# One transformer layer with sparse attention and thirty-two routed experts

A Trainium2 kernel in raw Bass, and a series of changes to it. Each change is traced through the code, then its result is given.

The kernel computes one layer over 512 tokens: two attention branches, one of them under a top-k index, their gated merge, 32 routed experts and a gated projection. Weights travel as numbered halves: the sync engine's `load` fills a raw buffer, Act's `split_high` copies the high part into a `w_hi` slot, DVE's `split_low` writes the remainder into `w_lo`, and PE multiplies both parts. The counts `hi_done`, `lo_done` and `half_started` identify a half only because each half raises each of them once, in order. The experts run as `expert(0)`, a loop of 15 trips over `expert(1, i)` and `expert(2, i)`, and `expert(NE - 1)`. PSUM banks pass between PE and the reading engines through the per-bank counts `bank_filled` and `bank_drained`.

## The inputs

The reference program's inputs, by name, type and shape:

~~~text
x: float32 [1, 512, 1024]
p: float32 [1, 1, 512, 256]
g_attn: float32 [1, 1024]
w_in: float32 [1, 1024, 5704]
w_br_a: float32 [1, 512, 1024]
w_br_b: float32 [1, 512, 1024]
w_out: float32 [1, 1024, 1024]
g_ffn: float32 [1, 1024]
w_grp: float32 [1, 1024, 4]
b_grp: float32 [1, 4]
w_rt: float32 [1, 1024, 32]
b_rt: float32 [1, 32]
w_gate: float32 [1, 32, 1024, 512]
w_up: float32 [1, 32, 1024, 512]
w_down: float32 [1, 32, 512, 1024]
g_ple: float32 [1, 1024]
w_ple_gate: float32 [1, 1024, 1024]
w_ple_proj: float32 [1, 256, 1024]
g_final: float32 [1024]
~~~

## The kernel

This version passes the check below. Parts that the changes do not touch are left out, as marked.

~~~python
import numpy as np
import concourse.bass as bass
from concourse import mybir
ALU = mybir.AluOpType
ACT = mybir.ActivationFunctionType
AX = mybir.AxisListType
F32 = mybir.dt.float32
I32 = mybir.dt.int32
F32R = mybir.dt.float32r
P = 128
S = 512
D = 1024
NT = S // P
KD = D // P
HD = 64
NH = 8
AW = NH * HD
ROT = HD // 4
HALF = ROT // 2
THETA = 500000.0
DSA_TOPK = min(256, S // 4)
NG, EPG = 4, 8
NE = NG * EPG
FE = 512
PLE = 256
EPS = 1e-6
NEG = -1.0e30
MARK = -3.0e38
CH = NT
HALF_W = 2048
RAW, RAW_E = 4, 6
SPLIT, SPLIT_E = 3, 4
AHEAD = 2
FIRST = 64
NOVER = 4 * S // (P + 1)
OOB = 1 << 20
IN_OFF = dict(qa=0, ka=AW, va=2 * AW, qb=3 * AW, kb=4 * AW, vb=5 * AW, iq=6 * AW,
              ix=7 * AW, ga=7 * AW + HD + NH, gb=7 * AW + HD + NH + D)
CONST_COLS = {}
# ... lines 40 to 45 left out
NCONST = _at
def constants():
    c = np.zeros((P, NCONST), np.float32)
    def put(name, value):
        a, b = CONST_COLS[name]
        c[:, a:b] = np.asarray(value, np.float32).reshape(P, b - a)
# ... lines 52 to 114 left out
def back_steps():
    st = [("ple_proj", n, 0) for n in range(2)]
    st += [("norm", "ple", 0)] + [("turn", "h3", c) for c in range(KD)]
    st += [("ple_gate", n, i) for n in range(2) for i in range(2)]
    st += [("norm", "final", 0)]
    return st
FRONT, BACK = front_steps(), back_steps()
WEIGHTS = ("z", "gate_a", "gate_b", "branch_a", "branch_b", "out", "ple_gate", "ple_proj")
N_EXP = 6 * NE
HALVES = [s for s in FRONT if s[0] in WEIGHTS]
N_FRONT = len(HALVES)
TAIL = [s for s in BACK if s[0] in WEIGHTS]
HALF_OF = {s: n for n, s in enumerate(HALVES)}
HALF_OF.update({s: N_FRONT + N_EXP + n for n, s in enumerate(TAIL)})
N_ALL = N_FRONT + N_EXP + len(TAIL)
LAST_OF = {"z": 1, "gate_a": 1, "gate_b": 1, "branch_a": 0, "branch_b": 0, "out": 1, "ple_gate": 1, "ple_proj": 0}
def last_half(s):
    return s[2] == (0 if s[1] == "ix" else LAST_OF[s[0]])
def place_banks():
# ... lines 134 to 170 left out
BANK = place_banks()
GATES = [(s[0], s[1], t) for s in FRONT + BACK if s[0] in ("gate_a", "gate_b", "ple_gate") and s[2] for t in range(NT)]
BRANCHES = [(s[0], s[1], t) for s in FRONT + BACK if s[0] in ("branch_a", "branch_b", "ple_proj") for t in range(NT)]
ROPES = ["iq", "ix", "qa", "ka", "qb", "kb"]
STAGE = {name: n % 2 for n, name in enumerate(ROPES)}
SPLIT_TURNS = ("h", "oa", "ob", "merged", "h2", "h3", "p")
ROW_TURNS = ("h", "merged", "h2", "h3")
def tile_and_half(a, i):
    return (i % NT, i // NT) if a == "merged" else (i // 2, i % 2)
def raw_turn(n):
    if n < N_FRONT:
        return n % RAW, 0, n // RAW + 1
    m = n - N_FRONT
    if m < N_EXP:
        k = m % RAW_E
        return ((N_FRONT + k) % RAW if k < RAW else k), 1, m // RAW_E + 1
    return raw_turn(N_FRONT + (m - N_EXP) % RAW)[0], 2, (m - N_EXP) // RAW + 1
def raw_before(n):
    if n < N_FRONT + RAW:
        return n - RAW
    m = n - N_FRONT
    if m < N_EXP:
        return n - RAW_E
    return N_FRONT + N_EXP - RAW_E + m - N_EXP if m < N_EXP + RAW else n - RAW
def split_slot(n):
    if n < N_FRONT:
        return n % SPLIT
    m = n - N_FRONT
    if m < N_EXP:
        return (N_FRONT + m % SPLIT_E) % SPLIT if m % SPLIT_E < SPLIT else SPLIT
    return split_slot(N_FRONT + (m - N_EXP) % SPLIT)
def split_before(n):
    if n < N_FRONT + SPLIT:
        return n - SPLIT
    m = n - N_FRONT
    if m < N_EXP:
        return n - SPLIT_E
    return N_FRONT + N_EXP - SPLIT_E + m - N_EXP if m < N_EXP + SPLIT else n - SPLIT
assert N_EXP % RAW_E == 0 and N_EXP % SPLIT_E == 0 and 12 % RAW_E == 0 and 12 % SPLIT_E == 0
def layer_kernel(nc, x, p, g_attn, w_in, w_br_a, w_br_b, w_out, g_ffn, w_grp, b_grp, w_rt, b_rt,
                 w_gate, w_up, w_down, g_ple, w_ple_gate, w_ple_proj, g_final, const, out):
    K = 1024
# ... lines 213 to 221 left out
    def sb(name, region, shape, dt=F32, skip=0):
        return nc.alloc_sbuf_tensor_at(name, shape, dt, offset=start[region] + skip)
    misc_at = [0]
    def tiny(name, shape, dt=F32):
        n = 4 * int(np.prod(shape[1:]))
        at = misc_at[0]
        misc_at[0] += (n + 31) // 32 * 32
        assert misc_at[0] <= size["misc"], name
        return nc.alloc_sbuf_tensor_at(name, shape, dt, offset=start["misc"] + at)
    def sem(name):
        return nc.alloc_semaphore(name)
# ... lines 233 to 297 left out
    def score(t):
        return work[:, score_at[t]:score_at[t] + (t + 1) * P]
# ... lines 300 to 310 left out
    def c(name):
        a, b = CONST_COLS[name]
        return cst[:, a:b]
    def c4(name, k):
        return c(name).rearrange("p (t k) -> p t k", k=k)
    ident = c("ident")
    psum = nc.alloc_psum_tensor("psum", [P, 8, S], F32)
    bank = [psum[:, b, :] for b in range(8)]
    h2_d = nc.dram_tensor("h2_rows", [S, D], F32, kind="Internal").ap()
    pairs_d = nc.dram_tensor("pair_rows", [2 * S, D], F32, kind="Internal").ap()
    table_d = nc.dram_tensor("slot_table", [P * NE * CH, 4], I32, kind="Internal").ap()
# ... lines 322 to 354 left out
    def claim(pe, step):
        b, n = BANK[step]
        if n > 1:
            pe.wait_ge(bank_drained[b], n - 1)
        return bank[b]
    def filled(eng, step):
        b, n = BANK[step]
        eng.wait_ge(bank_filled[b], n)
        return bank[b]
    def drained(eng, step):
        b, n = BANK[step]
        eng.wait_ge(bank_drained[b], n)
    def tile_of(s, t):
        return (s[0], s[1], "tile", t)
    def half_view(buf, n, k):
        w = HD + NH if n == HALF_OF[("z", "ix", 0)] else HALF_W // 4
        return buf[:, 0:k * w].rearrange("p (k n) -> p k n", k=k)
    def tiles_in(s):
        return KD if s[1] == "ix" else PLE // P if s[0] == "ple_proj" else 4
    def columns_of(n):
        if n == HALF_OF[("z", "ix", 0)]:
            return KD * (HD + NH)
        return HALF_W // 2 if n in (HALF_OF[("ple_proj", 0, 0)], HALF_OF[("ple_proj", 1, 0)]) else HALF_W
    def x_turns(n_rows):
        return psum[:, 0:2, :].rearrange("p b (k s) -> p (b k) s", k=4)[:, :, 0:n_rows]
    def h_turns(n_rows):
        return bank[4].rearrange("p (k s) -> p k s", k=FE // P)[:, :, 0:n_rows]
    def split_high(act, n, i=0):
        b, group, turns = raw_turn(n)
        act.wait_ge(raw_loaded[group][b], 16 * turns + 16 * (12 // RAW_E) * i)
        if split_before(n) == N_FRONT - 1:
            filled(act, ("out", 1, "tile", NT - 1))
        elif split_before(n) >= (0 if n < N_FRONT + SPLIT else N_FRONT):
            act.wait_ge(half_started, split_before(n) + 2 + 12 * i)
        elif n >= N_FRONT:
            for t in range(NT):
                filled(act, ("branch_b", 1, "tile", t))
        w = columns_of(n)
        act.copy(w_hi_at[split_slot(n)][:, 0:w], raw_at[b][:, 0:w]).then_inc(hi_done, 1)
    def split_low(dve, n, i=0):
        dve.wait_ge(hi_done, n + 1 + 12 * i)
        w, k = columns_of(n), split_slot(n)
        dve.tensor_tensor(w_lo_at[k][:, 0:w], raw_at[raw_turn(n)[0]][:, 0:w], w_hi_at[k][:, 0:w].bitcast(F32),
                          ALU.subtract).then_inc(lo_done, 1)
    def xt_view(v, b, n_rows):
        return v[:, b * KD * n_rows:(b + 1) * KD * n_rows].rearrange("p (k s) -> p k s", k=KD)
    EXPERT_HALVES = ("up0", "up1", "gate0", "gate1", "down0", "down1")
    LAST_HALVES = ("up0", "up1", "down0", "down1")
    OVER_HALVES = ("gate0", "gate1", "up0", "up1", "down0", "down1")
    BASE_E = N_FRONT + 2
    def wait_for(eng, sem_, value):
        if not isinstance(value, int) or value > 0:
            eng.wait_ge(sem_, value)
    def unit(u):
        return u // NT, u % NT
    BR = {"a": 0, "b": 1}
    NU = NH * NT
# ... lines 412 to 414 left out
    def _(sp):
# ... lines 416 to 418 left out
        def load(n, src, i=0):
            before = raw_before(n)
            if before >= (0 if n < N_FRONT + RAW else N_FRONT):
                sp.wait_ge(lo_done, before + 1 + 12 * i)
                if not isinstance(i, int):
                    sp.sem_inc(sp_steps, 1)
            elif n >= N_FRONT:
                sp.wait_ge(logits_t, 1)
            w = columns_of(n)
            k = src.shape[1]
            b, group, _ = raw_turn(n)
            sp.dma_start(raw_at[b][:, 0:w].rearrange("p (k n) -> p k n", k=k), src).then_inc(raw_loaded[group][b], 16)
        def source(s):
# ... lines 432 to 441 left out
            return by_rows(w[0])[:, k * i:k * (i + 1), a * 512:(a + 1) * 512]
        sp.dma_start(stage_tok[:, 0], x_v[:, 0]).then_inc(x_in[0], 16)
        sp.dma_start(gain[:], g_attn[0:1, :].partition_broadcast(P)).then_inc(gain_in, 16)
        sp.dma_start(cst[:, 0:P], const[:, 0:P]).then_inc(ident_in, 16)
        for t in range(1, NT):
            sp.dma_start(stage_tok[:, t], x_v[:, t]).then_inc(x_in[t], 16)
        for n, s in enumerate(HALVES):
            load(n, source(s))
            if n == 1:
                sp.dma_start(cst[:, P:], const[:, P:]).then_inc(const_in, 16)
        views = {"gate": w_gate[0].rearrange("e (p k) f -> e p k f", p=P),
                 "up": w_up[0].rearrange("e (p k) f -> e p k f", p=P),
                 "down": w_down[0].rearrange("e (k p) d -> e p k d", p=P)}
        def expert_source(name, e):
            what, h = name[:-1], int(name[-1])
            v = views[what][e]
            return v[:, :, h * 512:(h + 1) * 512] if what == "down" else v[:, 4 * h:4 * h + 4, :]
        def load_expert(e0, i=0):
            e = e0 + 2 * i
            names = EXPERT_HALVES if e0 != NE - 1 else LAST_HALVES
            for r, name in enumerate(names):
                load(BASE_E + 6 * e0 + r, expert_source(name, e + 1 if name.startswith("gate") else e), i)
        load(N_FRONT, expert_source("gate0", 0))
        load(N_FRONT + 1, expert_source("gate1", 0))
        load_expert(0)
        with sp.Fori(0, NE // 2 - 1) as i:
            load_expert(1, i)
            load_expert(2, i)
        load_expert(NE - 1)
        sp.wait_ge(over_list, 1)
        n_over = sp.value_load(over[0:1, 16:17], min_val=0, max_val=NOVER)
        with sp.If(n_over > 0):
            with sp.Fori(0, NOVER) as i:
                with sp.If(i < n_over):
                    sp.wait_ge(lo_done, N_FRONT + N_EXP)
                    code = sp.value_load(over[0:1, bass.ds(i, 1)], min_val=0, max_val=NE * CH - 1)
                    e = sp.snap(code // CH, min_val=0, max_val=NE - 1)
                    for r, name in enumerate(OVER_HALVES):
                        if r >= RAW:
                            sp.wait_ge(ov["lo"], 6 * i + (r - RAW + 1))
                            sp.sem_inc(sp_steps, 1)
# ... lines 483 to 500 left out
        for t in range(NT):
            sp.wait_ge(normed, 3 * NT + 1 + t)
            sp.dma_start(out_v[:, t], stage_tok[:, t]).then_inc(out_done, 16)
        sp.wait_ge(out_done, 16 * NT)
    @block.tensor
    def _(pe):
        def transposes(step, views):
            ps = claim(pe, step)
            for n, v in enumerate(views):
                mm = pe.transpose(ps[0:v.shape[1], n * P:(n + 1) * P], v, ident)
            mm.then_inc(bank_filled[BANK[step][0]], 1)
        def product(ps, pairs):
            for n, (a, b) in enumerate(pairs):
                mm = pe.matmul(ps, a, b, start=(n == 0), stop=(n == len(pairs) - 1))
            return mm
        def three(ps, left, right, first, last):
            ops = [(left[0], right[0]), (left[1], right[0]), (left[0], right[1])]
            mms = [pe.matmul(ps, a, b, start=first and n == 0, stop=last and n == 2) for n, (a, b) in enumerate(ops)]
            return mms[0], mms[2]
# ... lines 520 to 536 left out
        def front_step(s):
# ... lines 538 to 540 left out
            if kind == "turn":
                if s == ("turn", "h", 0):
                    pe.wait_ge(ident_in, 16)
                if a in ("h", "h2", "h3"):
                    pe.wait_ge(normed, NT * ("h", "h2", "h3").index(a) + tile_and_half(a, i)[0] + 1)
                elif a in ROPES and i == 0:
                    pe.wait_ge(roped, ROPES.index(a) + 1)
                elif a == "oa" and i == 0:
                    drained(pe, ("pv", "a", NU - 1))
# ... lines 550 to 582 left out
            elif kind == "ix_back":
                pe.wait_ge(ix_t, 2)
                ps, w = claim(pe, s), HD + NH
                for t in range(NT):
                    mm = pe.transpose(ps[:, t * w:(t + 1) * w], small[0:w, 5, t * P:(t + 1) * P], ident[0:w, 0:w])
                mm.then_inc(bank_filled[BANK[s][0]], 1)
            elif kind == "rel":
                t, h = a, i
# ... lines 591 to 596 left out
                pe.matmul(ps[:, 0:(t + 1) * P], iqt[lo:lo + HD, h // 2, t * P:(t + 1) * P],
                          ikt[lo:lo + HD, 0:(t + 1) * P], start=True, stop=True
                          ).then_inc(bank_filled[BANK[s][0]], 1)
            elif kind == "scores":
                h, t = unit(i)
# ... lines 602 to 607 left out
                pe.matmul(ps[:, 0:(t + 1) * P], qt[lo:lo + HD, h // 2, t * P:(t + 1) * P],
                          kt_[lo:lo + HD, h // 2, 0:(t + 1) * P], start=True, stop=True
                          ).then_inc(bank_filled[BANK[s][0]], 1)
            elif kind == "turn_p":
                h, t = unit(i)
                pe.wait_ge(exp_done, NU * BR[a] + i + 1)
                transposes(s, [small[:, 2 + i % 2, j * P:(j + 1) * P] for j in range(t + 1)])
            elif kind == "pv":
# ... lines 616 to 621 left out
                mm = product(ps[:, 0:HD], [(small[:, 4 + i % 2, j * P:(j + 1) * P], v_sb[:, j, h * HD:(h + 1) * HD])
                                           for j in range(t + 1)])
                mm.then_inc(bank_filled[BANK[s][0]], 1)
            elif kind in ("gate_a", "gate_b"):
                half_product(s, (act_hi, act_lo), 4 * i)
# ... lines 627 to 637 left out
            elif kind == "router":
# ... lines 639 to 642 left out
                for k in range(KD):
                    _, mm = three(bank[1][0:w, :], (wr_hi[:, k, :], wr_lo[:, k, :]), (act_hi[:, k, :], act_lo[:, k, :]),
                                  k == 0, k == KD - 1)
                mm.then_inc(logits_t, 1)
                pe.wait_ge(logits_t, 2)
                ps = claim(pe, s)
                for t in range(NT):
                    mm = pe.transpose(ps[:, t * w:(t + 1) * w], small[0:w, 5, t * P:(t + 1) * P], ident[0:w, 0:w])
                mm.then_inc(bank_filled[BANK[s][0]], 1)
            elif kind == "ple_gate":
                if (a, i) == (0, 0):
# ... lines 654 to 672 left out
        pe.wait_ge(member_f, 1)
        pe.matmul(bank[3][:, 0:1], c("before"), over_f[:, 0:1], start=True, stop=True).then_inc(list_done, 1)
        pe.wait_ge(member_f, 2)
        pe.matmul(bank[4][0:1, 0:16], c("code"), over_f[:, 8:24], start=True, stop=True)
        pe.matmul(bank[5][0:1, 0:1], c("ones")[:, 0:1], over_f[:, 0:1], start=True, stop=True).then_inc(list_done, 1)
        def turn_rows(b, done, n_rows=FIRST):
            pe.sem_inc(pe_steps, 1)
            for k in range(KD):
                mm = pe.transpose(x_turns(n_rows)[:, k, :], xg[0:n_rows, b, k:D:KD], ident[0:n_rows, 0:n_rows])
            mm.then_inc(done, 1)
        def turn_hidden(done, n_rows=FIRST):
            pe.sem_inc(pe_steps, 1)
            for k in range(FE // P):
                mm = pe.transpose(h_turns(n_rows)[:, k, :], small[0:n_rows, 1, k * P:(k + 1) * P],
                                  ident[0:n_rows, 0:n_rows])
            mm.then_inc(done, 1)
# ... lines 689 to 704 left out
        def half_at(name, n, b, i=0):
            pe.wait_ge(lo_done, n + 1 + 12 * i)
            return expert_half(name, b, split_slot(n), half_started)
# ... lines 708 to 712 left out
        half_at("gate1", N_FRONT + 1, 0).then_inc(gate_done, 1)
        def expert(e0, i=0):
            e, b, n = e0 + 2 * i, e0 % 2, BASE_E + 6 * e0
            more = e0 != NE - 1
            wait_for(pe, hid_done, e)
            half_at("up0", n, b, i)
            if more:
                pe.wait_ge(gathered, 16 * e + 32)
                pe.wait_ge(xt_done, e + 1)
                turn_rows(1 - b, x_turned)
            half_at("up1", n + 1, b, i).then_inc(up_done, 1)
            if more:
                pe.wait_ge(xt_done, e + 2)
                pe.wait_ge(silu_done, e + 1)
                half_at("gate0", n + 2, 1 - b, i)
            pe.wait_ge(hid_done, e + 1)
            wait_for(pe, ht_done, e)
            turn_hidden(hid_turned)
            if more:
                half_at("gate1", n + 3, 1 - b, i).then_inc(gate_done, 1)
                n += 2
            pe.wait_ge(ht_done, e + 1)
            wait_for(pe, y_done, e)
            half_at("down0", n + 2, b, i)
            half_at("down1", n + 3, b, i).then_inc(down_done, 1)
# ... lines 738 to 743 left out
        with pe.If(n_over > 0):
            with pe.Fori(0, NOVER) as i:
                with pe.If(i < n_over):
# ... lines 747 to 751 left out
                        if name == "down0":
                            pe.wait_ge(ov["hid"], i + 1)
                            turn_hidden(ov["hid_turned"], P)
                            pe.wait_ge(ov["ht"], i + 1)
                        pe.wait_ge(ov["lo"], 6 * i + r + 1)
                        mm = expert_half(name, 0, r % SPLIT, ov["started"], P)
                        if r % 2:
                            mm.then_inc(ov[name[:-1]], 1)
                    pe.wait_ge(ov["y"], i + 1)
                    pe.sem_inc(ov["pe_end"], 1)
        pe.wait_ge(y_done, NE)
        for s in BACK:
            front_step(s)
    @block.scalar
    def _(act):
        def square(n, t, junk):
            if n == 0:
                act.wait_ge(x_in[t], 16)
            if n:
                act.wait_ge(normed, NT * (n - 1) + t + 1)
            if n == 1:
                for m in range(2):
                    drained(act, ("out", m, "tile", t))
            if n == 2:
                act.wait_ge(pairs_added, t + 1)
            if n == 3:
                act.wait_ge(ple_added, NT + t + 1)
            if n and t == 0:
                before = {1: "merged", 2: "h2", 3: "h3"}[n]
                for k in range(KD):
                    filled(act, ("turn", before, k))
            act.activation(junk[:, t], (stage_tok if n == 0 else xres)[:, t], ACT.Square, accum_out=stat[:, t:t + 1]
                           ).then_inc(sumsq, 1)
        def square_root(n, t):
            act.wait_ge(sumsq, NT * n + t + 1)
            act.activation(stat[:, 4 + t:5 + t], stat[:, t:t + 1], ACT.Sqrt, scale=1.0 / D, bias=eps[:, 0:1]
                           ).then_inc(root, 1)
        def step(s):
            kind, a, i = s
            if kind in WEIGHTS and HALF_OF[s] + AHEAD < N_ALL:
                split_high(act, HALF_OF[s] + AHEAD)
            if kind == "norm":
                n = {"ffn": 1, "ple": 2, "final": 3}[a]
                for t in range(NT):
                    if n == 3 and t < NT - 1:
                        square_root(n, t)
                        continue
                    square(n, t, stage_tok)
                    square_root(n, t)
                return
            if kind == "turn":
                ps = filled(act, s)
                b = BANK[s][0]
                if a in SPLIT_TURNS:
                    if a in ROW_TURNS:
                        ps = ps.rearrange("p (k s) -> p k s", k=4)
                    act.copy(turn_dst(s)[0], ps).then_inc(turn_hi, 1)
                else:
                    act.copy(turn_dst(s), ps).then_inc(bank_drained[b], 1)
            elif kind == "z":
                if not last_half(s):
                    return
                if a == "ix":
                    act.wait_ge(ix_t, 1)
                    act.copy(small[0:HD + NH, 5, :], bank[7][0:HD + NH, :]).then_inc(ix_t, 1)
                    return
                if a in ROPES and ROPES.index(a) >= 2:
                    prev = ROPES[ROPES.index(a) - 2]
                    for cc in range(1 if prev == "ix" else NT):
                        filled(act, ("turn", prev, cc))
                for t in range(NT):
                    tile = tile_of(s, t)
                    ps, b = filled(act, tile), BANK[tile][0]
                    if a in ("va", "vb"):
                        act.copy(v_sb[:, t, :], ps[:]).then_inc(bank_drained[b], 1)
                    else:
                        act.copy(stage_z[:, STAGE[a], t, :], ps[:]).then_inc(bank_drained[b], 1)
            elif kind == "ix_back":
                v = filled(act, s)[:, 0:NT * (HD + NH)].rearrange("p (t k) -> p t k", t=NT)
                act.copy(stage_z[:, 1, :, 0:HD], v[:, :, 0:HD])
                act.copy(stage_z[:, 1, :, HD:2 * HD], v[:, :, 0:HD])
                act.activation(iws[:], v[:, :, HD:HD + NH], ACT.Copy, scale=float(np.float32(NH ** -0.5))
                               ).then_inc(bank_drained[BANK[s][0]], 1)
            elif kind == "router":
                act.wait_ge(logits_t, 1)
                act.copy(small[0:NG + NE, 5, :], bank[1][0:NG + NE, :]).then_inc(logits_t, 1)
            elif kind in ("gate_a", "gate_b", "ple_gate"):
                if not last_half(s):
                    return
                for t in range(NT):
                    ps, b = filled(act, tile_of(s, t)), BANK[tile_of(s, t)][0]
                    if (kind, a) == ("ple_gate", 1):
                        act.wait_ge(ple_added, t + 1)
                    elif GATES.index((kind, a, t)) >= NT:
                        kk, aa, tt = BRANCHES[GATES.index((kind, a, t)) - NT]
                        drained(act, (kk, aa, "tile", tt))
                    act.activation(small[:, t, :], ps[:], ACT.Sigmoid).then_inc(bank_drained[b], 1)
                    if (kind, a) == ("ple_gate", 1) and t:
                        square(3, t - 1, stage_tok)
            elif kind == "ple_proj" and a == 1:
                for n in range(2):
                    for t in range(NT):
                        ps, b = filled(act, (kind, n, "tile", t)), BANK[(kind, n, "tile", t)][0]
                        filled(act, (kind, 1, "tile", NT - 1))
                        act.copy(proj_sb[:, n, t, :], ps).then_inc(bank_drained[b], 1)
            elif kind == "rel":
                n = (a - 1) * NH + i
                ps = filled(act, s)
                b = BANK[s][0]
                if n >= 2:
                    act.wait_ge(acc_done, n - 1)
                act.activation(small[:, n % 2, 0:(a + 1) * P], ps[:, 0:(a + 1) * P], ACT.Relu, scale=HD ** -0.5
                               ).then_inc(bank_drained[b], 1)
            elif kind == "scores":
                h, t = unit(i)
                n = NU * BR[a] + i
                drained(act, s)
                if i >= 2:
                    filled(act, ("turn_p", a, i - 2))
                act.activation(small[:, 2 + i % 2, 0:(t + 1) * P], small[:, i % 2, 0:(t + 1) * P], ACT.Exp,
                               bias=nm[:, i % 4:i % 4 + 1], scale=-1.0, accum_out=rs[:, i % 4:i % 4 + 1]
                               ).then_inc(exp_done, 1)
            elif kind == "turn_p":
# ... lines 875 to 879 left out
                if i >= 2:
                    filled(act, ("pv", a, i - 2))
                act.copy(small[:, 4 + i % 2, 0:(t + 1) * P], ps[:, 0:(t + 1) * P]).then_inc(bank_drained[b], 1)
        act.wait_ge(eps_set, 1)
        for t in range(NT):
            square(0, t, junk0)
            square_root(0, t)
        act.dma_start(br[:, 0:NG], b_grp[0:1, :].partition_broadcast(P)).then_inc(small_in, 16)
        act.dma_start(br[:, NG:NG + NE], b_rt[0:1, :].partition_broadcast(P)).then_inc(small_in, 16)
        for s in FRONT:
            if s == ("turn", "oa", 0):
                act.wait_ge(normed, NT)
                act.dma_start(gain[:], g_ffn[0:1, :].partition_broadcast(P)).then_inc(gain_in, 16)
            if s == ("scores", "a", 0):
                filled(act, ("rel", NT - 1, NH - 1))
                act.dma_start(wr[:, :, 0:NG], w_grp[0].rearrange("(k p) n -> p k n", p=P)).then_inc(small_in, 16)
                act.dma_start(wr[:, :, NG:NG + NE], w_rt[0].rearrange("(k p) n -> p k n", p=P)).then_inc(small_in, 16)
            if s == ("turn", "oa", 0):
                act.wait_ge(small_in, 64)
                act.copy(wr_hi[:], wr[:]).then_inc(wr_split, 1)
            if s == ("out", 0, 0):
                for t in range(NT):
# ... lines 902 to 914 left out
        act.wait_ge(normed, 2 * NT)
        act.dma_start(h2_d.rearrange("(t p) d -> p t d", p=P), stage_tok).then_inc(h2_out, 16)
        act.dma_start(gain[:], g_ple[0:1, :].partition_broadcast(P)).then_inc(gain_in, 16)
        act.wait_ge(fill_ready, 1)
# ... lines 919 to 926 left out
        act.activation(rs_small[:, 3 * NT:4 * NT], rs_small[:, 2 * NT:3 * NT], ACT.Exp).then_inc(gexp_done, 1)
        act.wait_ge(table_written, 16 * 2 * NT)
        act.dma_start(table[:, 0:NE * CH, :].rearrange("p n w -> p (n w)"), table_d.rearrange("(p n) w -> p (n w)", p=P)
                      ).then_inc(table_in, 16)
        def rows_high(b, done, n_rows=FIRST):
            act.copy(xt_view(xt_hi, b, n_rows), x_turns(n_rows)).then_inc(done, 1)
        def silu(done, n_rows=FIRST):
            act.activation(small[0:n_rows, 0, :], bank[2][0:n_rows, :], ACT.Silu).then_inc(done, 1)
        def hidden_high(done, n_rows=FIRST):
            act.copy(ht_hi[:, :, 0:n_rows], h_turns(n_rows)).then_inc(done, 1)
        def weigh(b, done, n_rows=FIRST):
            act.activation(y_sb[0:n_rows, b], psum[0:n_rows, 5:7, :].rearrange("p b s -> p (b s)"), ACT.Copy,
                           scale=pair_of[0:n_rows, b, 2:3].bitcast(F32)).then_inc(done, 1)
        act.wait_ge(x_turned, 1)
        rows_high(0, xt_hi_done)
        act.wait_ge(gate_done, 1)
        silu(silu_done)
        def expert(e0, i=0):
            e, b, n = e0 + 2 * i, e0 % 2, BASE_E + 6 * e0
            more = e0 != NE - 1
            split_high(act, n + 2, i)
            if more:
                act.wait_ge(x_turned, e + 2)
                wait_for(act, up_done, e)
                rows_high(1 - b, xt_hi_done)
            split_high(act, n + 3, i)
            if more:
                split_high(act, n + 4, i)
            act.wait_ge(hid_turned, e + 1)
            wait_for(act, down_done, e)
            hidden_high(ht_hi_done)
            if more:
                split_high(act, n + 5, i)
                if e0 + 2 < NE:
                    split_high(act, n + 6, i)
                act.wait_ge(gate_done, e + 2)
                act.wait_ge(hid_done, e + 1)
                silu(silu_done)
                split_high(act, n + 7, i)
            act.wait_ge(down_done, e + 1)
            wait_for(act, scattered, 16 * e)
            act.wait_ge(pairs_set, e + 1)
            weigh(b, y_done)
        expert(0)
        with act.Fori(0, NE // 2 - 1) as i:
            expert(1, i)
            expert(2, i)
        expert(NE - 1)
        act.wait_ge(over_list, 1)
        n_over = act.value_load(over[0:1, 16:17], min_val=0, max_val=NOVER)
        with act.If(n_over > 0):
            with act.Fori(0, NOVER) as i:
                with act.If(i < n_over):
                    act.wait_ge(ov["turned"], i + 1)
                    rows_high(0, ov["xt_hi"], P)
                    for r, name in enumerate(OVER_HALVES):
# ... lines 983 to 988 left out
                        else:
                            act.wait_ge(half_started, N_FRONT + N_EXP)
                            act.wait_ge(down_done, NE)
                        act.copy(w_hi[:, r % SPLIT, :], raw[:, r % RAW, :]).then_inc(ov["hi"], 1)
                    act.wait_ge(ov["hid_turned"], i + 1)
                    hidden_high(ov["ht_hi"], P)
# ... lines 995 to 1007 left out
    def _(dve):
        chain = [0]
        def link(ins):
            chain[0] += 1
            ins.then_inc(dve_chain, 1)
            dve.wait_ge(dve_chain, chain[0])
# ... lines 1014 to 1026 left out
        def step(s):
# ... lines 1028 to 1050 left out
            if kind == "turn":
# ... lines 1052 to 1058 left out
                ps = bank[b].rearrange("p (k s) -> p k s", k=4) if a in ROW_TURNS else bank[b]
                dve.tensor_tensor(lo, ps, hi.bitcast(F32), ALU.subtract).then_inc(bank_drained[b], 1)
            elif kind == "rel":
                t, h = a, i
# ... lines 1063 to 1074 left out
            elif kind == "scores":
# ... lines 1076 to 1082 left out
                dve.tensor_tensor_reduce(out=small[:, i % 2, 0:w], in0=ps[:, 0:w], in1=bias, scale=-HD ** -0.5,
                                         scalar=3.0e38, op0=ALU.add, op1=ALU.min, accum_out=nm[:, i % 4:i % 4 + 1]
                                         ).then_inc(bank_drained[b], 1)
            elif kind == "turn_p":
                if not i % 2:
# ... lines 1088 to 1090 left out
                if i >= 2:
                    filled(dve, ("pv", a, i - 2))
                dve.tensor_copy(small[:, 4 + i % 2, 0:(t + 1) * P], ps[:, 0:(t + 1) * P]).then_inc(bank_drained[b], 1)
            elif kind == "pv":
                h, t = unit(i)
                link(dve.reciprocal(ri[:, i % 4:i % 4 + 1], rs[:, i % 4:i % 4 + 1]))
                ps = filled(dve, s)
                dve.tensor_scalar(o_sb[a][:, t, h * HD:(h + 1) * HD], ps[:, 0:HD], ri[:, i % 4:i % 4 + 1], None, ALU.mult
                                  ).then_inc(bank_drained[b], 1)
            elif kind in ("branch_a", "branch_b"):
                gate = "gate_" + kind[-1]
                for t in range(NT):
# ... lines 1103 to 1106 left out
                    if kind == "branch_a":
                        dve.tensor_tensor(dst, small[:, t, :], ps[:], ALU.mult).then_inc(bank_drained[b], 1)
                    else:
                        tmp = small[:, 4 + t % 2, :]
                        dve.tensor_tensor(tmp, small[:, t, :], ps[:], ALU.mult).then_inc(bank_drained[b], 1)
                        drained(dve, tile)
                        drained(dve, ("branch_a", a, "tile", t))
                        dve.tensor_tensor(dst, dst, tmp, ALU.add).then_inc(merged_done, 1)
            elif kind == "out":
                if not last_half(s):
                    return
                for t in range(NT):
# ... lines 1119 to 1121 left out
                    dst = xres[:, t, a * 512:(a + 1) * 512]
                    dve.tensor_tensor(dst, dst, ps[:], ALU.add).then_inc(bank_drained[b], 1)
                    if a and t:
                        norm(1, xres, t - 1)
            elif kind == "ple_gate":
                if not last_half(s):
                    return
                for t in range(NT):
# ... lines 1130 to 1132 left out
                    dst = xres[:, t, a * 512:(a + 1) * 512]
                    dve.tensor_tensor(dst, dst, small[:, t, :], ALU.add).then_inc(ple_added, 1)
        n_turned = [0]
        def topk_round(r):
            if r == 0:
                dve.wait_ge(acc_done, (NT - 1) * NH)
            for t in range(1, NT):
                if r:
                    dve.wait_ge(mark_done, (NT - 1) * (r - 1) + t)
                dve.max(m8[:, t, :], score(t)).then_inc(max_done, 1)
            for t in range(1, NT):
                dve.wait_ge(max_done, (NT - 1) * r + t)
                dve.match_replace(score(t), m8[:, t, :], score(t), MARK).then_inc(mark_done, 1)
        def select():
            for t in range(1, NT):
                dve.wait_ge(mark_done, (NT - 1) * (DSA_TOPK // 8 - 1) + t)
                dve.tensor_scalar(score(t), score(t), 0.9 * MARK, NEG, ALU.is_gt, ALU.mult).then_inc(selected, 1)
            dve.wait_ge(selected, NT - 1)
        def route():
            def small_col(n):
                return rs_small[:, n * NT:(n + 1) * NT]
            def spread(v, k):
                return v.unsqueeze(2).to_broadcast([P, NT, k])
            def first_largest(dst, src, top, desc, k, tmp):
                link(dve.tensor_reduce(top, src, AX.X, ALU.max))
                link(dve.tensor_tensor(tmp, src, spread(top, k), ALU.is_equal))
                link(dve.tensor_tensor(tmp, tmp, desc, ALU.mult))
                link(dve.tensor_reduce(small_col(9), tmp, AX.X, ALU.max))
                link(dve.tensor_tensor(dst, tmp, spread(small_col(9), k), ALU.is_equal))
            def block_(n, k=NE):
                return rt[:, n * NT * NE:n * NT * NE + NT * k].rearrange("p (t k) -> p t k", t=NT)
# ... lines 1164 to 1168 left out
            dve.tensor_tensor(logits, ps[:, 0:NT * (NG + NE)].rearrange("p (t k) -> p t k", t=NT),
                              br[:].unsqueeze(1).to_broadcast([P, NT, NG + NE]), ALU.add).then_inc(bank_drained[r_], 1)
            drained(dve, ("router", 0, 0))
            first_largest(group, logits[:, :, 0:NG], gmax, c4("desc_group", NG), NG, block_(7, NG))
# ... lines 1173 to 1217 left out
            dve.wait_ge(count_done, 1)
            dve.tensor_tensor(over_f[:, 0:1], bank[2][:, 0:1], c("limit"), ALU.is_gt).then_inc(member_f, 1)
            dve.wait_ge(list_done, 1)
            link(dve.tensor_copy(over_f[:, 1:2], bank[3][:, 0:1]))
            dve.tensor_scalar(over_f[:, 8:24], c("places"), over_f[:, 1:2], over_f[:, 0:1], ALU.is_equal, ALU.mult
                              ).then_inc(member_f, 1)
            dve.wait_ge(list_done, 2)
            link(dve.tensor_copy(over[0:1, 0:16], bank[4][0:1, 0:16]))
            dve.tensor_copy(over[0:1, 16:17], bank[5][0:1, 0:1]).then_inc(over_list, 1)
        dve.memset(eps[:], EPS).then_inc(eps_set, 1)
        dve.memset(table[:], OOB).then_inc(fill_ready, 1)
        dve.memset(rows[:], 0).then_inc(fill_ready, 1)
        norm(0, stage_tok, 0)
        for s in FRONT:
            if s == ("turn", "oa", 0):
                dve.wait_ge(wr_split, 1)
                dve.tensor_tensor(wr_lo[:], wr[:], wr_hi[:].bitcast(F32), ALU.subtract).then_inc(wr_split, 1)
            if s == ("router", 0, 0):
                split_low(dve, N_FRONT + 2)
                split_low(dve, N_FRONT + 3)
            step(s)
            if s in (("turn", "h", 3), ("turn", "h", KD - 1)):
                split_low(dve, 0 if s[2] == 3 else 1)
        route()
        def rows_low(b, done, n_rows=FIRST):
            dve.tensor_tensor(xt_view(xt_lo, b, n_rows), x_turns(n_rows), xt_view(xt_hi, b, n_rows).bitcast(F32),
                              ALU.subtract).then_inc(done, 1)
        def hidden(done, n_rows=FIRST):
            dve.tensor_tensor(small[0:n_rows, 1, :], small[0:n_rows, 0, :], bank[3][0:n_rows, :], ALU.mult
                              ).then_inc(done, 1)
        def hidden_low(done, n_rows=FIRST):
            dve.tensor_tensor(ht_lo[:, :, 0:n_rows], h_turns(n_rows), ht_hi[:, :, 0:n_rows].bitcast(F32), ALU.subtract
                              ).then_inc(done, 1)
        dve.wait_ge(xt_hi_done, 1)
        rows_low(0, xt_done)
        def expert(e0, i=0):
            e, b, n = e0 + 2 * i, e0 % 2, BASE_E + 6 * e0
            more = e0 != NE - 1
            split_low(dve, n + 2, i)
            if more:
                dve.wait_ge(xt_hi_done, e + 2)
                rows_low(1 - b, xt_done)
            split_low(dve, n + 3, i)
            dve.wait_ge(silu_done, e + 1)
            dve.wait_ge(up_done, e + 1)
            wait_for(dve, hid_turned, e)
            hidden(hid_done)
            if more:
                split_low(dve, n + 4, i)
            dve.wait_ge(ht_hi_done, e + 1)
            hidden_low(ht_done)
            if more:
                split_low(dve, n + 5, i)
                split_low(dve, n + 6, i)
                split_low(dve, n + 7, i)
        expert(0)
        with dve.Fori(0, NE // 2 - 1) as i:
            expert(1, i)
            expert(2, i)
        expert(NE - 1)
        dve.wait_ge(over_list, 1)
        n_over = dve.value_load(over[0:1, 16:17], min_val=0, max_val=NOVER)
        with dve.If(n_over > 0):
            with dve.Fori(0, NOVER) as i:
                with dve.If(i < n_over):
                    dve.wait_ge(ov["xt_hi"], i + 1)
                    rows_low(0, ov["xt"], P)
                    for r, name in enumerate(OVER_HALVES):
                        dve.wait_ge(ov["hi"], 6 * i + r + 1)
                        dve.tensor_tensor(w_lo[:, r % SPLIT, :], raw[:, r % RAW, :], w_hi[:, r % SPLIT, :].bitcast(F32),
                                          ALU.subtract).then_inc(ov["lo"], 1)
# ... lines 1289 to 1298 left out
    def _(pool):
        chain = [0]
        def link(ins):
            chain[0] += 1
            ins.then_inc(pool_chain, 1)
            pool.wait_ge(pool_chain, chain[0])
# ... lines 1305 to 1331 left out
        def gather(b, done, n_rows=FIRST):
            pool.sem_inc(pool_steps, 1)
            pool.indirect_dma_start(out=xg[0:n_rows, b], out_offset=None, in_=h2_d,
                                    in_offset=bass.IndirectOffsetOnAxis(ap=row_of[0:n_rows, b, 0:1], axis=0),
                                    bounds_check=S - 1, oob_is_err=False).then_inc(done, 16)
        def scatter(b, done, n_rows=FIRST):
            pool.sem_inc(pool_steps, 1)
            pool.indirect_dma_start(out=pairs_d,
                                    out_offset=bass.IndirectOffsetOnAxis(ap=pair_of[0:n_rows, b, 1:2], axis=0),
                                    in_=y_sb[0:n_rows, b], in_offset=None,
                                    bounds_check=2 * S - 1, oob_is_err=False).then_inc(done, 16)
        pool.wait_ge(table_in, 16)
        for e in range(2):
            pool.tensor_copy(row_of[:, e, :], table[:, CH * e, :]).then_inc(rows_set, 1)
        for e in range(2):
# ... lines 1347 to 1349 left out
            gather(e, gathered)
        def expert(e0, i=0):
            e, b = e0 + 2 * i, e0 % 2
            if e0 != NE - 1:
                pool.wait_ge(gathered, 16 * e + 32)
                pool.tensor_copy(row_of[:, b, :].unsqueeze(1), table[:, bass.ds(CH * (e + 2), 1), :]
                                 ).then_inc(rows_set, 1)
                pool.wait_ge(rows_set, e + 3)
                pool.wait_ge(x_turned, e + 1)
                gather(b, gathered)
            wait_for(pool, scattered, 16 * e)
            pool.tensor_copy(pair_of[:, b, :].unsqueeze(1), table[:, bass.ds(CH * e, 1), :]).then_inc(pairs_set, 1)
            pool.wait_ge(pairs_set, e + 1)
            pool.wait_ge(y_done, e + 1)
            scatter(b, scattered)
# ... lines 1365 to 1387 left out
_INS = ["x", "p", "g_attn", "w_in", "w_br_a", "w_br_b", "w_out", "g_ffn", "w_grp", "b_grp", "w_rt", "b_rt",
        "w_gate", "w_up", "w_down", "g_ple", "w_ple_gate", "w_ple_proj", "g_final"]
def kernel(**inputs):
# ... lines 1391 to 1394 left out
    for name in _INS:
        a = np.ascontiguousarray(inputs[name])
        arrays[f"in_{name}"] = a
        args.append(nc.dram_tensor(f"in_{name}", a.shape, mybir.dt.from_np(a.dtype), kind="ExternalInput").ap())
    arrays["constants"] = constants()
    args.append(nc.dram_tensor("constants", (P, NCONST), F32, kind="ExternalInput").ap())
    out = nc.dram_tensor("out", (1, S, D), F32, kind="ExternalOutput").ap()
# ... lines 1402 to 1405 left out
~~~

## The check

Each version is built for the chip and then run in the instruction-level simulator with its race detector on. The run must end, and the outputs must be finite and agree with the reference within bounds. A version can fail by a data race (a PSUM bank conflict among them), a semaphore race, a deadlock, NaN or inf, wrong values, a read of memory that it has not written, or a refusal by the build. The simulator fills memory that was never written with NaN and refuses most reads of bytes that still belong to an earlier tile.

## Change 1, to the kernel above

~~~diff
--- before.py
+++ after.py
@@ -464,6 +464,8 @@
         load(N_FRONT, expert_source("gate0", 0))
         load(N_FRONT + 1, expert_source("gate1", 0))
         load_expert(0)
+        sp.wait_ge(table_in, 16)
+        sp.sem_inc(sp_steps, 1)
         with sp.Fori(0, NE // 2 - 1) as i:
             load_expert(1, i)
             load_expert(2, i)
@@ -764,6 +766,12 @@
             front_step(s)
     @block.scalar
     def _(act):
+        def projected():
+            for m in range(2):
+                for t in range(NT):
+                    tile = ("ple_proj", m, "tile", t)
+                    filled(act, ("ple_proj", 1, "tile", NT - 1))
+                    act.copy(proj_sb[:, m, t, :], filled(act, tile)).then_inc(bank_drained[BANK[tile][0]], 1)
         def square(n, t, junk):
             if n == 0:
                 act.wait_ge(x_in[t], 16)
@@ -798,6 +806,8 @@
                         continue
                     square(n, t, stage_tok)
                     square_root(n, t)
+                    if (n, t) == (2, 0):
+                        projected()
                 return
             if kind == "turn":
                 ps = filled(act, s)
@@ -848,12 +858,6 @@
                     act.activation(small[:, t, :], ps[:], ACT.Sigmoid).then_inc(bank_drained[b], 1)
                     if (kind, a) == ("ple_gate", 1) and t:
                         square(3, t - 1, stage_tok)
-            elif kind == "ple_proj" and a == 1:
-                for n in range(2):
-                    for t in range(NT):
-                        ps, b = filled(act, (kind, n, "tile", t)), BANK[(kind, n, "tile", t)][0]
-                        filled(act, (kind, 1, "tile", NT - 1))
-                        act.copy(proj_sb[:, n, t, :], ps).then_inc(bank_drained[b], 1)
             elif kind == "rel":
                 n = (a - 1) * NH + i
                 ps = filled(act, s)
@@ -939,30 +943,29 @@
                            scale=pair_of[0:n_rows, b, 2:3].bitcast(F32)).then_inc(done, 1)
         act.wait_ge(x_turned, 1)
         rows_high(0, xt_hi_done)
+        split_high(act, N_FRONT + 4)
         act.wait_ge(gate_done, 1)
         silu(silu_done)
         def expert(e0, i=0):
             e, b, n = e0 + 2 * i, e0 % 2, BASE_E + 6 * e0
             more = e0 != NE - 1
-            split_high(act, n + 2, i)
+            split_high(act, n + 3, i)
             if more:
                 act.wait_ge(x_turned, e + 2)
                 wait_for(act, up_done, e)
                 rows_high(1 - b, xt_hi_done)
-            split_high(act, n + 3, i)
-            if more:
                 split_high(act, n + 4, i)
+                split_high(act, n + 5, i)
             act.wait_ge(hid_turned, e + 1)
             wait_for(act, down_done, e)
             hidden_high(ht_hi_done)
             if more:
-                split_high(act, n + 5, i)
-                if e0 + 2 < NE:
-                    split_high(act, n + 6, i)
+                split_high(act, n + 6, i)
+                split_high(act, n + 7, i)
                 act.wait_ge(gate_done, e + 2)
                 act.wait_ge(hid_done, e + 1)
                 silu(silu_done)
-                split_high(act, n + 7, i)
+                split_high(act, n + 8, i)
             act.wait_ge(down_done, e + 1)
             wait_for(act, scattered, 16 * e)
             act.wait_ge(pairs_set, e + 1)
@@ -1250,26 +1253,29 @@
                               ).then_inc(done, 1)
         dve.wait_ge(xt_hi_done, 1)
         rows_low(0, xt_done)
+        split_low(dve, N_FRONT + 4)
         def expert(e0, i=0):
             e, b, n = e0 + 2 * i, e0 % 2, BASE_E + 6 * e0
             more = e0 != NE - 1
-            split_low(dve, n + 2, i)
             if more:
+                split_low(dve, n + 3, i)
                 dve.wait_ge(xt_hi_done, e + 2)
                 rows_low(1 - b, xt_done)
-            split_low(dve, n + 3, i)
+                split_low(dve, n + 4, i)
             dve.wait_ge(silu_done, e + 1)
             dve.wait_ge(up_done, e + 1)
             wait_for(dve, hid_turned, e)
             hidden(hid_done)
             if more:
-                split_low(dve, n + 4, i)
+                split_low(dve, n + 5, i)
+            else:
+                split_low(dve, n + 3, i)
             dve.wait_ge(ht_hi_done, e + 1)
             hidden_low(ht_done)
             if more:
-                split_low(dve, n + 5, i)
                 split_low(dve, n + 6, i)
                 split_low(dve, n + 7, i)
+                split_low(dve, n + 8, i)
         expert(0)
         with dve.Fori(0, NE // 2 - 1) as i:
             expert(1, i)
~~~

The change moves the `proj_sb` copies from the `ple_proj` step into the `ple` norm, splits expert halves one earlier on Act and DVE, and makes the sync engine await `table_in`. Two things are to be checked: whether `projected()` empties every `ple_proj` bank before its next claim without a circular wait, and whether the shifted `split_high` and `split_low` calls cover each half once, in order.

Every copy in `projected()` waits for `("ple_proj", 1, "tile", NT - 1)`, as did the branch that is removed, so the eight tiles occupy eight different banks and fill without needing each other's drain. Ahead of the copies Act now waits for `normed` NT + 1, already passed at `act.wait_ge(normed, 2 * NT)`, for `pairs_added` 1, and for the `h2` turns of the front.

The next claim is the `h3` turn, which PE holds until `normed` 2·NT + 1. That needs the root of tile 0, which `square_root(2, 0)` issues before `projected()`. Root, copies and turns follow one another without a circle, and each bank is drained once.

Act and DVE both split `N_FRONT + 4`, then n+3 to n+8 with n = N_FRONT + 2 + 6e. Expert 30 ends at N_FRONT + 190, and expert 31 adds only n+3 = N_FRONT + 191, the last of 192. `split_high(n + 8)` waits until `down1`, half n+5, begins. That half needs `split_low(n + 5)`, which precedes `hidden_low`, and the earlier `y_done`; neither waits for n+8.

Verdict: it passes the check.

Result: the version passed the check.

## Change 2, to the kernel above

~~~diff
--- before.py
+++ after.py
@@ -939,6 +939,8 @@
                            scale=pair_of[0:n_rows, b, 2:3].bitcast(F32)).then_inc(done, 1)
         act.wait_ge(x_turned, 1)
         rows_high(0, xt_hi_done)
+        split_high(act, N_FRONT + 2)
+        split_high(act, N_FRONT + 3)
         act.wait_ge(gate_done, 1)
         silu(silu_done)
         def expert(e0, i=0):
@@ -1232,9 +1234,6 @@
             if s == ("turn", "oa", 0):
                 dve.wait_ge(wr_split, 1)
                 dve.tensor_tensor(wr_lo[:], wr[:], wr_hi[:].bitcast(F32), ALU.subtract).then_inc(wr_split, 1)
-            if s == ("router", 0, 0):
-                split_low(dve, N_FRONT + 2)
-                split_low(dve, N_FRONT + 3)
             step(s)
             if s in (("turn", "h", 3), ("turn", "h", KD - 1)):
                 split_low(dve, 0 if s[2] == 3 else 1)
~~~

The change adds `split_high` calls for `N_FRONT + 2` and `N_FRONT + 3` after Act's first `rows_high`, and removes DVE's `split_low` calls for those halves before the router step. Two things are to be checked: whether `w_lo` holds both halves when `lo_done` admits the first expert's `up0` and `up1`, and whether `hi_done` rises exactly once per half.

Halves `N_FRONT + 2` and `N_FRONT + 3` are `up0` and `up1` of expert 0, admitted at `lo_done` N_FRONT + 3 and N_FRONT + 4. With the router calls removed, DVE's next split is `split_low(dve, n + 2, i)` in `expert(0)`, half N_FRONT + 4. It raises `lo_done` to N_FRONT + 3, so `up0` would be admitted without its low part.

In the kernel above, DVE waits for `hi_done` N_FRONT + 4 before `route()`, whose table feeds the gathers that lead to `x_turned`. Act's first `rows_high` stands behind `act.wait_ge(x_turned, 1)`, so `hi_done` is already N_FRONT + 4 there. The added calls are second copies and raise it to N_FRONT + 5 and N_FRONT + 6.

DVE's split of N_FRONT + 4 waits for exactly N_FRONT + 5, so the repeated copy releases it. `raw_turn` puts that half in raw buffer 4, and only Act's own split of it, behind `gate_done` and `silu`, waits for its load. DVE reads the buffer unordered with the DMA: a data race, met before `up0` is admitted.

Verdict: it fails with a data race.

Result: the version failed with a data race.

~~~text
RaceCondition: Single-core race (core 0)
READ(raw_more_hi_53) without proper synchronization with prior op WRITE(raw_more_hi_53) that updates expert_loaded_4 to 16, but this READ only waited on expert_loaded_4 >= 0. The prior op is SDMA packets on HWDGE queue of SP (qSPDynamicHW) engines 0,1,2,3,4,5,6,7,8,9,10,11,12,13,14,15 (#42 on engine 0).
Prior Instruction I-186 :  SP DMACopy wait:S[logits_t]>=1 out=[dt.float32@raw_more_hi_53_set:[[2048, 128], [1, 2048]]] in=[dt.float32@in_w_gate_set+524288:[[4096, 128], [1, 2048]]] queue=qSPDynamicHW mode=Copy oob_is_err=True cce_op=AluOpType.bypass single_packet=False ant_dge_precooked=True  update:S[expert_loaded_4]+=16
[cut]
~~~

## Change 3, to the kernel above

~~~diff
--- before.py
+++ after.py
@@ -464,6 +464,8 @@
         load(N_FRONT, expert_source("gate0", 0))
         load(N_FRONT + 1, expert_source("gate1", 0))
         load_expert(0)
+        sp.wait_ge(table_in, 16)
+        sp.sem_inc(sp_steps, 1)
         with sp.Fori(0, NE // 2 - 1) as i:
             load_expert(1, i)
             load_expert(2, i)
@@ -939,19 +941,20 @@
                            scale=pair_of[0:n_rows, b, 2:3].bitcast(F32)).then_inc(done, 1)
         act.wait_ge(x_turned, 1)
         rows_high(0, xt_hi_done)
+        split_high(act, N_FRONT + 4)
         act.wait_ge(gate_done, 1)
         silu(silu_done)
         def expert(e0, i=0):
             e, b, n = e0 + 2 * i, e0 % 2, BASE_E + 6 * e0
             more = e0 != NE - 1
-            split_high(act, n + 2, i)
+            split_high(act, n + 3, i)
             if more:
                 act.wait_ge(x_turned, e + 2)
                 wait_for(act, up_done, e)
                 rows_high(1 - b, xt_hi_done)
-            split_high(act, n + 3, i)
             if more:
                 split_high(act, n + 4, i)
+                split_high(act, n + 5, i)
             act.wait_ge(hid_turned, e + 1)
             wait_for(act, down_done, e)
             hidden_high(ht_hi_done)
@@ -1232,9 +1235,6 @@
             if s == ("turn", "oa", 0):
                 dve.wait_ge(wr_split, 1)
                 dve.tensor_tensor(wr_lo[:], wr[:], wr_hi[:].bitcast(F32), ALU.subtract).then_inc(wr_split, 1)
-            if s == ("router", 0, 0):
-                split_low(dve, N_FRONT + 2)
-                split_low(dve, N_FRONT + 3)
             step(s)
             if s in (("turn", "h", 3), ("turn", "h", KD - 1)):
                 split_low(dve, 0 if s[2] == 3 else 1)
@@ -1250,26 +1250,28 @@
                               ).then_inc(done, 1)
         dve.wait_ge(xt_hi_done, 1)
         rows_low(0, xt_done)
+        split_low(dve, N_FRONT + 4)
         def expert(e0, i=0):
             e, b, n = e0 + 2 * i, e0 % 2, BASE_E + 6 * e0
             more = e0 != NE - 1
-            split_low(dve, n + 2, i)
+            split_low(dve, n + 3, i)
             if more:
                 dve.wait_ge(xt_hi_done, e + 2)
                 rows_low(1 - b, xt_done)
-            split_low(dve, n + 3, i)
+            if more:
+                split_low(dve, n + 4, i)
             dve.wait_ge(silu_done, e + 1)
             dve.wait_ge(up_done, e + 1)
             wait_for(dve, hid_turned, e)
             hidden(hid_done)
             if more:
-                split_low(dve, n + 4, i)
+                split_low(dve, n + 5, i)
             dve.wait_ge(ht_hi_done, e + 1)
             hidden_low(ht_done)
             if more:
-                split_low(dve, n + 5, i)
                 split_low(dve, n + 6, i)
                 split_low(dve, n + 7, i)
+                split_low(dve, n + 8, i)
         expert(0)
         with dve.Fori(0, NE // 2 - 1) as i:
             expert(1, i)
~~~

The change adds early splits of `N_FRONT + 4`, shifts DVE's expert splits and some of Act's by one half, removes DVE's two splits before the router, and adds a `table_in` wait. Two things are to be checked: whether Act's `split_high` calls produce every half that `split_low` consumes, once each, and whether `N_FRONT + 2` and `N_FRONT + 3` reach `w_lo` before PE uses them.

Act splits `N_FRONT + 4`, then per expert n+3, n+4, n+5 and, from lines left as they were, n+5, n+6, n+7. Half n+5 is made twice and n+8 never, while DVE consumes n+3 to n+8. In expert 0 even the first n+5, half N_FRONT + 7, waits for `half_started` N_FRONT + 5, so `gate0` must have begun, and PE issues `gate0` after `up1`. This miscount acts only after `up1`.

The removed router calls raised `lo_done` to N_FRONT + 3 and N_FRONT + 4. Those values now come from DVE's splits of N_FRONT + 4 and N_FRONT + 5, and they admit `up0` and `up1`. For `up0` the slot is one that the front's halves used, so PE multiplies an old low part.

For `up1`, `split_slot(N_FRONT + 3)` has m % SPLIT_E = 3 and returns `SPLIT`, a slot that front halves, placed by `n % SPLIT`, never use. Its next writer is N_FRONT + 7, still to come. PE reads `w_lo_at[SPLIT]` before any split has written it.

Verdict: it reads memory that it has not written, or goes out of bounds.

Result: the version read memory that it had not written, or went out of bounds.

~~~text
RuntimeError: Attempt to read data for sbuf tensor w_lo_more_56 (id: 13) accessed memory that's potentially conflicting with
  - ot_b_hi_73 (line 223, 
~~~

## Change 4, on top of change 1

~~~diff
--- before.py
+++ after.py
@@ -1253,29 +1253,28 @@
                               ).then_inc(done, 1)
         dve.wait_ge(xt_hi_done, 1)
         rows_low(0, xt_done)
-        split_low(dve, N_FRONT + 4)
+        split_low(dve, N_FRONT + 2)
+        split_low(dve, N_FRONT + 3)
         def expert(e0, i=0):
             e, b, n = e0 + 2 * i, e0 % 2, BASE_E + 6 * e0
             more = e0 != NE - 1
+            split_low(dve, n + 2, i)
             if more:
-                split_low(dve, n + 3, i)
                 dve.wait_ge(xt_hi_done, e + 2)
                 rows_low(1 - b, xt_done)
-                split_low(dve, n + 4, i)
+            split_low(dve, n + 3, i)
             dve.wait_ge(silu_done, e + 1)
             dve.wait_ge(up_done, e + 1)
             wait_for(dve, hid_turned, e)
             hidden(hid_done)
             if more:
-                split_low(dve, n + 5, i)
-            else:
-                split_low(dve, n + 3, i)
+                split_low(dve, n + 4, i)
             dve.wait_ge(ht_hi_done, e + 1)
             hidden_low(ht_done)
             if more:
+                split_low(dve, n + 5, i)
                 split_low(dve, n + 6, i)
                 split_low(dve, n + 7, i)
-                split_low(dve, n + 8, i)
         expert(0)
         with dve.Fori(0, NE // 2 - 1) as i:
             expert(1, i)
~~~

The change returns DVE's expert splits to `n + 2` through `n + 7` and replaces its `split_low(N_FRONT + 4)` with calls for `N_FRONT + 2` and `N_FRONT + 3`, leaving Act one half ahead. Two things are to be checked: whether DVE and Act progress without waiting on each other in a cycle, and whether `lo_done` rises once per half, as `half_at` and `load` assume.

Act's calls are those of the version it starts from: `N_FRONT + 4`, then n+3 to n+8. `split_high(n + 8)` needs `down1`, half n+5, to begin. PE then needs `lo_done` n+6 and `ht_done` e+1, and DVE reaches `hidden_low` and `split_low(n + 5)` with high parts that Act has already made. DVE's n+7 needs only `split_high(n + 7)`, issued once `down0` begins. There is no cycle.

DVE's router step still calls `split_low(dve, N_FRONT + 2)` and `split_low(dve, N_FRONT + 3)`, so `lo_done` is N_FRONT + 4 before the experts. The two added calls split the same halves a second time.

The sync engine's `load` of N_FRONT + 8 goes into the same raw buffer as N_FRONT + 2, since both have k = 2. It waits for `lo_done` N_FRONT + 3, met at the router, and for `table_in` 16, which precedes Pool's gathers and hence `rows_low(0, xt_done)`. The DMA may therefore refill the buffer while the second `split_low(dve, N_FRONT + 2)` reads it; `hi_done` N_FRONT + 3 orders neither. That is a data race, and a low part computed from the new bytes would be wrong.

Verdict: it fails with a data race.

Result: the version failed with a data race.

~~~text
RaceCondition: Single-core race (core 0)
READ(raw_50) without proper synchronization with prior op WRITE(raw_50) that updates expert_loaded_1 to 32, but this READ only waited on expert_loaded_1 >= 16. The prior op is SDMA packets on HWDGE queue of SP (qSPDynamicHW) engines 0,1,2,3,4,5,6,7,8,9,10,11,12,13,14,15 (#46 on engine 0).
Prior Instruction I-214 :  SP DMACopy out=[dt.float32@raw_50_set+2048:[[8192, 128], [1, 2048]], R64[SP_bcreg0_lo:SP_bcreg0_hi]] in=[dt.float32@in_w_up_set:R[SP_tmp_212][[4096, 128], [1, 2048]], R64[SP_bcreg0_lo:SP_bcreg0_hi]] queue=qSPDynamicHW mode=Copy oob_is_err=True cce_op=AluOpType.bypass single_packet=False ant_dge_precooked=True  update:S[expert_loaded_1]+=16
[cut]
~~~
